# A change to a kernel

A Trainium2 kernel in Tile. Each change is traced through the code before it is run; then its result is given, and at the end why.

## The inputs

From the reference program:

~~~python
D_MODEL = 1024
BATCH = 1
SEQ = 256
DEPTH = 2
CTX_LEN = 256
GRID_W = 64
N_HEADS = 8
QK_NOPE_DIM = 128
QK_ROPE_DIM = 64
V_HEAD_DIM = 128
Q_LORA_RANK = 256
KV_LORA_RANK = 256
ROPE_BASE = 10000.0
Q_BLOCK = 128
MLA_SCALE = (QK_NOPE_DIM + QK_ROPE_DIM) ** -0.5
MLA_WIDTH = N_HEADS * V_HEAD_DIM
S5_WIDTH = 1024
S5_GROUP = 16
S5_GROUPS = S5_WIDTH // S5_GROUP
S5_STATE = 64
DT_MIN = 1e-3
DT_MAX = 1e-1
D_FF = 2816
FFN_RESIDUAL_WEIGHT = 0.5
N_ADA = 9
EPS = 1e-6
IN_SPLITS = (Q_LORA_RANK, KV_LORA_RANK, QK_ROPE_DIM, S5_WIDTH, D_MODEL)
IN_COLS = Q_LORA_RANK + KV_LORA_RANK + QK_ROPE_DIM + S5_WIDTH + 2 * D_MODEL
kernel_name = "hybrid_mla_s5_macaron_dit"
~~~

The reference program's inputs, by name, type and shape:

~~~text
x: float32 [1, 256, 1024]
c: float32 [1, 1024]
ctx: float32 [1, 256, 1024]
c_ctx: float32 [1024]
ada_w: float32 [2, 1024, 9216]
ada_b: float32 [2, 9216]
norm_pre: float32 [2, 3, 1024]
norm_post: float32 [2, 3, 1024]
ffn_w_gate: float32 [2, 2, 1024, 2816]
ffn_w_up: float32 [2, 2, 1024, 2816]
ffn_w_down: float32 [2, 2, 2816, 1024]
w_in: float32 [2, 1024, 3648]
q_norm: float32 [2, 256]
w_uq: float32 [2, 256, 1536]
kv_norm: float32 [2, 256]
w_ukv: float32 [2, 256, 2048]
w_o_mla: float32 [2, 1024, 1024]
s5_a_re: float32 [2, 2, 64, 64]
s5_a_im: float32 [2, 2, 64, 64]
s5_log_dt: float32 [2, 2, 64]
s5_b_re: float32 [2, 2, 64, 64, 16]
s5_b_im: float32 [2, 2, 64, 64, 16]
s5_c_re: float32 [2, 2, 64, 16, 64]
s5_c_im: float32 [2, 2, 64, 16, 64]
s5_d: float32 [2, 1024]
glu_w: float32 [2, 1024, 1024]
glu_b: float32 [2, 1024]
w_o_s5: float32 [2, 1024, 1024]
w_out: float32 [2, 1024, 1024]
~~~

## The kernel

This version passes the check below. Parts that the changes do not touch are left out, as marked.

~~~python
from contextlib import ExitStack
import numpy as np
import concourse.bass as bass
import concourse.tile as tile
from concourse import mybir
F32 = mybir.dt.float32
F32R = mybir.dt.float32r
I32 = mybir.dt.int32
AF = mybir.ActivationFunctionType
ALU = mybir.AluOpType
PSUM = bass.MemoryType.PSUM
DRAM = bass.MemoryType.DRAM
L = 2
D = 1024
TOK = 512
NB = 8
FF_SEGS = (5, 5, 4, 4, 4)
LEAD = 4
LATE_A, LATE_B, LATE_C, URGENT = 50, 0, 300, 500
SCALE = float((128 + 64) ** -0.5)
EPS = 1e-6
TEMPS = ("sq", "bc", "pn", "po", "rs", "sg", "rp", "adr")
SLOTS, HALVES, S5_SLOTS = 42, 12, 22
MAGIC = 12582912.0
def _ap(t, extra, dims):
    a = t if isinstance(t, bass.AP) else t[:]
    return bass.AP(tensor=a.tensor, offset=a.offset + extra, ap=[list(a.ap[0])] + [list(d) for d in dims])
def _f(t):
    return t.bitcast(F32)
def _ffn_plan():
    segs, b0 = [], 0
    for n in FF_SEGS:
        segs.append(list(range(b0, b0 + n)))
        b0 += n
    plan = [("gu", 0, b) for b in segs[0]]
    for i in range(1, len(segs)):
        lead = segs[i][:1] if i < len(segs) - 1 else segs[i]
        plan += [("gu", i, b) for b in lead]
        plan.append(("dn", i - 1, None))
        plan += [("gu", i, b) for b in segs[i][len(lead):]]
    plan.append(("dn", len(segs) - 1, None))
    return segs, plan
class Trunk:
    def __init__(self, tc, ctx, io):
        self.tc = tc
        self.nc = tc.nc
        self.io = io
        self.n = 0
        pool = lambda name, **kw: ctx.enter_context(tc.tile_pool(name=name, bufs=1, **kw))
        self.cp = pool("consts")
        self.xp = pool("resid")
        self.wp = pool("weights")
        self.bp = pool("blocks")
        self.pp = pool("psum", space=PSUM)
        self.dp = pool("scratch", space=DRAM)
        self.now = 0.0
        self.fillers = []
    def name(self, p):
        self.n += 1
        return f"{p}{self.n}"
    def const(self, shape, dt=F32, name="c"):
        return self.cp.tile(shape, dt, name=self.name(name))
    def blk(self, n=512, dt=F32, name="b"):
        if n <= 256 and name in TEMPS:
            return self.bp.tile([128, 256], dt, name=self.name(name), tag="half", bufs=HALVES)[:, 0:n]
        return self.bp.tile([128, 512], dt, name=self.name(name), tag="slot", bufs=SLOTS)[:, 0:n]
    def sblk(self, n=512, dt=F32, name="b"):
        return self.bp.tile([128, 512], dt, name=self.name(name), tag="s5", bufs=S5_SLOTS)[:, 0:n]
    def sm(self, n, dt=F32, tag="sm"):
        return self.bp.tile([128, n], dt, name=self.name(tag), tag=f"{tag}{n}", bufs=2 if n >= 64 else 6)
    def acc(self):
        return self.pp.tile([128, 512], F32, name=self.name("acc"), tag="acc", bufs=3)
    def aux(self):
        return self.pp.tile([128, 512], F32, name=self.name("aux"), tag="aux", bufs=2)
    def wide(self):
        return self.pp.tile([128, 1024], F32, name=self.name("wide"), tag="wide", bufs=1)
    def add_filler(self, gen, interval, delay=0.0, late=0):
        def lowered():
            while True:
                with self.tc.high_priority(-late):
                    d = next(gen, 0)
                if d == 0:
                    return
                yield d
        self.fillers.append([self.now + delay, interval, lowered() if late else gen, gen])
    def tick(self, ns):
        self.now += ns
        for f in list(self.fillers):
            while f[0] <= self.now:
                try:
                    d = next(f[2])
                except StopIteration:
                    self.fillers.remove(f)
                    break
                f[0] += f[1] if d is None else d
    def drain(self, gen=None):
        for f in list(self.fillers):
            if gen is None or f[3] is gen:
                for _ in f[2]:
                    pass
                self.fillers.remove(f)
    RAW, SPL = 5, 4
    LA_S, LA_D = 4, 8
    def set_stream(self, items):
        self.chunks = [(src[:, c:min(c + 512, n)], min(512, n - c), hold)
                       for src, n, hold in items for c in range(0, n, 512)]
        self.count = [-(-n // 512) for _, n, _ in items]
        self.i_raw = self.i_spl = self.i_get = self.i_item = 0
        self.raws, self.spls = {}, {}
    def _pump(self, extra=0):
        nc = self.nc
        tgt_s = min(self.i_get + self.LA_S + 2 * extra, len(self.chunks))
        tgt_d = min(self.i_get + self.LA_D + 2 * extra, len(self.chunks))
        while self.i_spl < tgt_s or self.i_raw < tgt_d:
            if self.i_raw < tgt_d and self.i_raw < self.i_spl + self.RAW:
                src, n, _ = self.chunks[self.i_raw]
                t = self.wp.tile([128, 512], F32, name=self.name("raw"), tag="raw", bufs=self.RAW)
                nc.sync.dma_start(t[:, 0:n], src)
                self.raws[self.i_raw] = t
                self.i_raw += 1
            elif self.i_spl < tgt_s:
                _, n, hold = self.chunks[self.i_spl]
                r = self.raws.pop(self.i_spl)[:, 0:n]
                if hold:
                    hi, lo = self.blk(n, F32R, "whh"), self.blk(n, F32R, "whl")
                else:
                    hi, lo = (self.wp.tile([128, 512], F32R, name=self.name(t), tag=t, bufs=self.SPL)[:, 0:n]
                              for t in ("whi", "wlo"))
                nc.scalar.activation(hi, r, AF.Copy)
                (nc.gpsimd if hold else nc.vector).tensor_tensor(lo, r, _f(hi), op=ALU.subtract)
                self.spls[self.i_spl] = hi, lo
                self.i_spl += 1
            else:
                break
    def wget(self):
        self._pump()
        n = self.count[self.i_item]
        w = [self.spls.pop(self.i_get + i) for i in range(n)]
        self.i_get += n
        self.i_item += 1
        return w
    def mm3(self, out, w, u, rhs, start, stop, shared=False):
        nc = self.nc
        w, u = w[u // 4], u % 4
        hi, lo = w[0][:, u * 128:u * 128 + 128], w[1][:, u * 128:u * 128 + 128]
        rh, rl = rhs
        nc.tensor.matmul(out, hi, rh, start=start, stop=False, skip_group_check=shared)
        nc.tensor.matmul(out, hi, rl, start=False, stop=False, skip_group_check=shared)
        nc.tensor.matmul(out, lo, rh, start=False, stop=stop, skip_group_check=shared)
    def gemm(self, out, w, rhs, u0=0):
        for k, r in enumerate(rhs):
            self.mm3(out, w, u0 + k, r, k == 0, k == len(rhs) - 1)
    def split(self, src, n=512, hi=None, lo=None, scale=None):
        hi = self.blk(n, F32R, "hi") if hi is None else hi
        lo = self.blk(n, F32R, "lo") if lo is None else lo
        self.nc.scalar.activation(hi, src, AF.Copy)
        self.nc.vector.tensor_tensor(lo, src, _f(hi), op=ALU.subtract)
        return hi, lo
    def part(self, t, h):
        if t.shape[-1] == 256:
            return t.rearrange("p (s k) -> p s k", s=8)
        return t.rearrange("p (s h k) -> p s h k", s=8, h=2)[:, :, h, :]
    def flat(self, t):
        return t.rearrange("p (s k) -> p s k", s=8)
    def region(self, r, n=1):
        return self.misc[:, 128 + 64 * r:128 + 64 * (r + n)]
    def stat(self, r, w, q):
        for j in range(4):
            self.nc.tensor.matmul(self.region(r)[32 * j:32 * j + 32], w, q[:, 64 * j:64 * j + 64],
                                  start=False, stop=False, skip_group_check=True)
# ... lines 171 to 184 left out
    def rstd(self, r, width, n=1):
        v = self.blk(64 * n, name="rs")
        self.nc.vector.tensor_scalar(v, self.region(r, n), 1.0 / width, EPS, op0=ALU.mult, op1=ALU.add)
        return self.rsqrt(v)
    def spread(self, p, y):
        p = self.aux()[:, 0:256] if p is None else p
        for j in range(4):
            self.nc.tensor.matmul(p[:, 64 * j:64 * j + 64], self.ident[:, 32 * j:32 * j + 1].to_broadcast([128, 128]),
                                  y, start=True, stop=True)
        return p
    def squares(self, src):
        q = self.blk(256, name="sq")
        self.nc.scalar.activation(self.flat(q) if len(src.shape) == 3 else q, src, AF.Square)
        return q
    def close(self, l, s, i, h, po, fast):
        G, G2 = self.gcoef[l, s]
        c = i * 2 + h
        q = self.squares(po)
        xy = self.blk(256, name="sq")
        e = self.nc.vector if fast else self.nc.gpsimd
        e.tensor_tensor(self.flat(xy), self.part(self.x[i][:], h), po, op=ALU.mult)
        self.stat(3 * h, self.ones, q)
        self.stat(3 * h + 1, G2[:, c:c + 1].to_broadcast([128, 32]), q)
        self.stat(3 * h + 2, G[:, c:c + 1].to_broadcast([128, 32]), xy)
    ADA_AHEAD = 4
    def ada_gen(self, units):
        nc = self.nc
        pieces = [(l, m, h, kt) for l, m in units for h in range(2) for kt in range(8)]
        tiles = {}
        nxt = 0
        def load(upto):
            nonlocal nxt
            while nxt < min(upto, len(pieces)):
                l, m, h, kt = pieces[nxt]
                w = (self.blk(512, name="aw") if nxt < 32 else
                     self.bp.tile([128, 512], F32, name=self.name("aw"), tag="aw", bufs=self.ADA_AHEAD))
                c = m * 1024 + h * 512
                nc.sync.dma_start(w, self.io["ada_w"][l, kt * 128:(kt + 1) * 128, c:c + 512])
                tiles[nxt] = w
                nxt += 1
        tail = []
        def finish(l, m, h, row):
            tp = self.aux()[:, 0:128]
            nc.tensor.transpose(tp, row, self.ident)
            c = m * 8 + h * 4
            nc.vector.tensor_tensor(_ap(self.mods[l], c * 2, [[2, 4], [1, 2]]), _ap(tp, 0, [[32, 4], [1, 2]]),
                                    _ap(self.adab, l * 72 + c, [[1, 4], [0, 2]]), op=ALU.add)
            if h == 1:
                self.have[l, m] = True
# ... lines 234 to 250 left out
    def modv(self, l, m):
        return self.mods[l][:, m * 16:(m + 1) * 16]
    def make_coef(self, l, s):
        nc = self.nc
        while not all(self.have.get((l, m)) for m in (3 * s, 3 * s + 1)):
            next(self.ada)
        A = self.const([128, 16], name="cA")
        g = self.npre[:, (l * 3 + s) * 8:(l * 3 + s) * 8 + 8].unsqueeze(2).to_broadcast([128, 8, 2])
        v = self.modv(l, 3 * s + 1).rearrange("p (b r) -> p b r", r=2)
        o = A.rearrange("p (b r) -> p b r", r=2)
        nc.vector.tensor_scalar(o, v, 1.0, None, op0=ALU.add)
        nc.vector.tensor_tensor(o, o, g, op=ALU.mult)
        self.coef[l, s] = (A, self.modv(l, 3 * s))
    def make_gcoef(self, l, s, weight):
        nc = self.nc
        while not self.have.get((l, 3 * s + 2)):
            next(self.ada)
        G = self.const([128, 16], name="cG")
        g = self.npost[:, (l * 3 + s) * 8:(l * 3 + s) * 8 + 8].unsqueeze(2).to_broadcast([128, 8, 2])
        v = self.modv(l, 3 * s + 2).rearrange("p (b r) -> p b r", r=2)
        o = G.rearrange("p (b r) -> p b r", r=2)
        nc.vector.tensor_tensor(o, v, g, op=ALU.mult)
        if weight != 1.0:
            nc.vector.tensor_scalar(G, G, weight, None, op0=ALU.mult)
        G2 = self.const([128, 16], name="cG2")
        nc.vector.tensor_tensor(G2, G, G, op=ALU.mult)
        self.gcoef[l, s] = G, G2
    def lead(self, nrm, evac):
        ws = []
        halves = (1,) if nrm.xonly else (0, 1)
        for h in halves:
            banks = None
            for k in range(NB):
                with self.tc.high_priority(URGENT):
                    nrm.block(h, k)
                if banks is None:
                    banks = [self.acc() for _ in range(LEAD // 2)]
                rhs = tuple(self.part(t, h) for t in nrm.h[k])
                for j in range(LEAD):
                    if len(ws) == j:
                        ws.append(self.wget())
                    c = j % 2 * 256
                    self.mm3(banks[j // 2][:, c:c + 256], ws[j], k, rhs, k == 0 and c == 0, k == NB - 1, True)
                self.now += LEAD * 345
            for j in range(LEAD // 2):
                evac(h, j, banks[j])
    def fill_ada(self, n):
        for _ in range(n):
            if next(self.ada, 0) == 0:
                return
    def gated(self, sg, pg, pu, out):
        nc = self.nc
        nc.scalar.activation(sg, pg, AF.Silu)
        nc.vector.tensor_tensor(sg, sg, pu, op=ALU.mult)
        nc.scalar.activation(out[0], sg, AF.Copy)
        nc.vector.tensor_tensor(out[1], sg, _f(out[0]), op=ALU.subtract)
    def ffn(self, l, f, xonly, nrm, nxt):
        nc = self.nc
        n = 256 if xonly else 512
        pu = 1.35 * n
        s = 0 if f == 0 else 2
        y = [None] * NB
        segs, plan = _ffn_plan()
        g = {}
        def evac(h, j, bank):
            if j not in g:
                g[j] = self.blk(n, F32R, "hi"), self.blk(n, F32R, "lo")
            sg = self.flat(self.blk(256, name="sg"))
            self.gated(sg, self.flat(bank[:, 0:256]), self.flat(bank[:, 256:512]), [self.part(t, h) for t in g[j]])
        self.lead(nrm, evac)
        hh = nrm.h
        for kind, si, b in plan[LEAD // 2:]:
# ... lines 323 to 334 left out
            u = 0
            for ob in range(NB):
                po = self.acc()[:, 0:n]
                for k in range(len(seg)):
                    if u % 8 == 0:
                        w = self.wget()
                    self.mm3(po, w, u % 8, g[seg[k]], k == 0, k == len(seg) - 1)
                    u += 1
                if si == 0:
                    y[ob] = self.blk(n, name="y")
                    nc.scalar.activation(y[ob], po, AF.Copy)
                    if ob == 0:
                        self.gate = y[ob][:, 0:1]
                else:
                    nc.vector.tensor_tensor(y[ob], y[ob], po, op=ALU.add)
                self.tick(len(seg) * pu)
        self.make_gcoef(l, s, 0.5)
        out = nxt(y)
        ws = []
        for h in ((1,) if xonly else (0, 1)):
            u = 0
            for ob in range(NB):
                po = self.acc()[:, 0:256]
                for k in range(len(seg)):
                    if u // 8 == len(ws):
                        ws.append(self.wget())
                    rhs = tuple(self.part(t, h) for t in g[seg[k]])
                    self.mm3(po, ws[u // 8], u % 8, rhs, k == 0, k == len(seg) - 1)
                    u += 1
                yv = self.part(y[ob], h)
                nc.vector.tensor_tensor(yv, yv, self.flat(po), op=ALU.add)
                self.close(l, s, ob, h, yv, ob > 5)
                self.now += len(seg) * 345
                if h == 1:
                    self._pump(ob // 2 + 1)
            with self.tc.high_priority(URGENT):
                out.chain(h)
        return out
    def mixer(self, l, last, nrm, nxt):
        nc = self.nc
        xo = last
        n = 256 if xo else 512
        U = 1.35 * 512
        Un = 1.35 * n
        def perm(t):
            return t.rearrange("p (s h k) -> p h s k", s=8, h=2)
        def xcols(t):
            return perm(t)[:, 1]
# ... lines 383 to 387 left out
        def store_u(b):
            nc.gpsimd.dma_start(self.u_dram[l][b].rearrange("s p k -> p s k"),
                                ut.pop(b).rearrange("p (s k) -> p s k", s=8))
            self.u_ready = b + 1
        def evac(hf, j, bank):
            for i in range(2):
                b = 2 * j + i
                if hf == 0:
                    ut[b] = self.blk(name="u")
                nc.scalar.activation(self.part(ut[b], hf), self.flat(bank[:, i * 256:i * 256 + 256]), AF.Copy)
                if hf == 1:
                    store_u(b)
# ... lines 400 to 423 left out
            def fin():
                rs = self.rstd(r0, 256, nn // 256)
                nc.vector.memset(self.region(r0, nn // 256), 0.0)
                bc = self.aux()[:, 0:nn]
                for c in range(0, nn, 256):
                    self.spread(bc[:, c:c + 256], rs[:, c // 4:c // 4 + 64])
                out = []
                for b in range(2):
                    nc.vector.scalar_tensor_tensor(raw[b], raw[b], gcol[:, l * 2 + b:l * 2 + b + 1], bc,
                                                   op0=ALU.mult, op1=ALU.mult)
                    out.append(self.split(raw[b], nn))
                return out
# ... lines 436 to 458 left out
        def reload(j, b):
            t = self.blk(n, name="sgr")
            nc.gpsimd.dma_start(t, self.sig_dram[l][j, b, :, 0:n])
            return t
# ... lines 463 to 465 left out
        def load_y(b):
            yv, uv = self.blk(n, name="ys"), self.blk(n, name="ur")
            kk = n // 8
            ys = self.y_dram[l][b].rearrange("s p k -> p s k")[:, :, 0:kk]
            us = self.u_dram[l][b].rearrange("s p k -> p s k")[:, :, k0:64]
            nc.gpsimd.dma_start(yv.rearrange("p (s k) -> p s k", s=8), ys)
            nc.gpsimd.dma_start(uv.rearrange("p (s k) -> p s k", s=8), us)
            yu[b] = yv, uv
        def gelu(b):
            yv, uv = yu.pop(b)
            nc.vector.scalar_tensor_tensor(yv, uv, self.sd[:, l * 8 + b:l * 8 + b + 1], yv, op0=ALU.mult, op1=ALU.add)
            nc.scalar.activation(uv, yv, AF.Gelu_apprx_tanh)
            z.append(uv)
# ... lines 479 to 509 left out
        mm = []
        for b in range(NB):
# ... lines 512 to 514 left out
            p = self.acc()
            self.gemm(p[:, 0:n], w, zz)
            sg = sgs.pop(b)
            nc.vector.tensor_tensor(sg, sg, p[:, 0:n], op=ALU.mult)
            nc.vector.tensor_tensor(sg, sg, m1[b], op=ALU.add)
            mm.append(self.split(sg, n))
            self.tick(8 * Un)
        self.make_gcoef(l, 1, 1.0)
        y = [self.blk(n, name="y") for _ in range(NB)]
        out = nxt(y)
        whole = NB if xo else 4
        for b in range(whole):
            w = self.wget()
            p = self.acc()
            self.gemm(p[:, 0:n], w, mm)
            nc.scalar.activation(y[b], p[:, 0:n], AF.Copy)
            for hf in ((1,) if xo else (0, 1)):
                self.close(l, 1, b, hf, self.part(y[b], hf), xo and b > 5)
            if xo and b >= 4:
                self._pump(b - 3)
            self.tick(8 * Un)
        if xo:
            with self.tc.high_priority(URGENT):
                out.chain(1)
            return out
        ws = []
        for hf in (0, 1):
            for b in range(whole, NB):
                if hf == 0:
                    ws.append(self.wget())
                p = self.acc()[:, 0:256]
                self.gemm(p, ws[b - whole], [tuple(self.part(t, hf) for t in m) for m in mm])
                yv = self.part(y[b], hf)
                nc.scalar.activation(yv, self.flat(p), AF.Copy)
                self.close(l, 1, b, hf, yv, b > 5)
                self.now += 8 * 345
                if hf == 1:
                    self._pump(b - whole + 1)
            with self.tc.high_priority(URGENT):
                out.chain(hf)
        return out
    def rope(self, t):
        nc = self.nc
        p = self.aux()[:, 0:256]
        nc.tensor.matmul(p, self.rot, t, start=True, stop=True)
        r = self.blk(256, name="rp")
        nc.vector.tensor_tensor(r, self.sin, p, op=ALU.mult)
        nc.vector.tensor_tensor(t, t, self.cos, op=ALU.mult)
        nc.vector.tensor_tensor(t, t, r, op=ALU.add)
# ... lines 564 to 608 left out
        def score(p, qs, kv, j, c, nk):
            (qh, ql), st = qs[0][j], qs[1][j]
            kh, kl = kv[0][j]
            a = slice(0, 64) if j == 0 else slice(64, 128)
            ks = slice(0, nk)
            nc.tensor.matmul(p, qh[:, c], kh[:, ks], start=True, stop=False)
            nc.tensor.matmul(p, qh[:, c], kl[:, ks], start=False, stop=False)
            nc.tensor.matmul(p, ql[:, c], kh[:, ks], start=False, stop=False)
            nc.tensor.matmul(p, st[:, c], krh[:, ks], start=False, stop=False)
            nc.tensor.matmul(p, st[a, c], krl[a, ks], start=False, stop=True)
        def softmax(p, nk):
            mx, ss = self.sm(1, tag="mx"), self.sm(1, tag="ss")
            nc.vector.tensor_reduce(mx, p, axis=mybir.AxisListType.X, op=ALU.max)
            nc.vector.tensor_scalar(mx, mx, -SCALE, None, op0=ALU.mult)
            e = self.blk(nk, name="pr")
            nc.scalar.activation(e, p, AF.Exp, bias=mx, scale=SCALE, accum_out=ss)
            nc.vector.reciprocal(ss, ss)
            nc.vector.tensor_scalar(e, e, ss, None, op0=ALU.mult)
            return e
        parts = (1,) if xo else (1, 0)
        def scores(qs, kv, j):
            out = {}
            for half in parts:
                nk = 512 if half else 256
                for t in range(2):
                    p = self.acc()[:, 0:nk]
                    c0 = (x0 if half else 0) + t * 128
                    score(p, qs, kv, j, slice(c0, c0 + 128), nk)
                    out[half, t] = softmax(p, nk)
            return out
# ... lines 639 to 684 left out
    def cmul(self, ore, oim, are, aim, bre, bim, tmp):
        v = self.nc.vector.tensor_tensor
        v(ore, are, bre, op=ALU.mult)
        v(tmp[0], aim, bim, op=ALU.mult)
        v(ore, ore, tmp[0], op=ALU.subtract)
        v(oim, are, bim, op=ALU.mult)
        v(tmp[1], aim, bre, op=ALU.mult)
        v(oim, oim, tmp[1], op=ALU.add)
    def s5_tables(self, l):
        nc = self.nc
        v = nc.vector
        W = 192
# ... lines 697 to 703 left out
        are, aim, ldt = prm[:, 0:W], prm[:, W:2 * W], prm2
        tt = [self.sblk(512, name="ta") for _ in range(8)]
        T = [t[:, i * W:(i + 1) * W] for t in tt for i in range(2)][:15]
        x, th, kf, r, q, tw, em, ex, u, u2, s, c, sh, omc, sn = T
        nc.scalar.activation(ldt, ldt, AF.Exp)
        v.tensor_tensor(x, are, ldt, op=ALU.mult)
# ... lines 710 to 750 left out
        v.tensor_tensor(inv, are, are, op=ALU.mult)
# ... lines 752 to 755 left out
        v.tensor_tensor(f1, nr, are, op=ALU.mult)
# ... lines 757 to 759 left out
        v.tensor_tensor(f2, ni, are, op=ALU.mult)
# ... lines 761 to 767 left out
        A = slice(0, 64)
# ... lines 769 to 773 left out
        pc, ps = [cs[:, A]], [sn[:, A]]
# ... lines 775 to 782 left out
        def ladder(cols):
            tc_, ts_ = self.sblk(512, name="lc"), self.sblk(512, name="ls")
            w1, w2 = self.sblk(512, name="w1"), self.sblk(512, name="w2")
            C, S, W1, W2 = (t.rearrange("p (c j) -> p c j", j=8) for t in (tc_, ts_, w1, w2))
            v.memset(C[:, :, 0:1], 1.0)
            v.memset(S[:, :, 0:1], 0.0)
            for m, (a, b) in zip((1, 2, 4), cols):
                bb = [t.unsqueeze(2).to_broadcast([128, 64, m]) for t in (a, b)]
                self.cmul(C[:, :, m:2 * m], S[:, :, m:2 * m], C[:, :, 0:m], S[:, :, 0:m], bb[0], bb[1],
                          (W1[:, :, 0:m], W2[:, :, 0:m]))
            return tc_, ts_
        E = {}
# ... lines 795 to 798 left out
        X = {}
        tmp = [self.sblk(512, name="xt") for _ in range(2)]
        V = lambda t: t.rearrange("p (c j) -> p c j", j=8)
# ... lines 802 to 828 left out
        B = slice(64, 192)
# ... lines 830 to 834 left out
    def s5_build(self, l):
# ... lines 836 to 839 left out
        X, F, E = self.s5t["X"], self.s5t["F"], self.s5t["E"]
# ... lines 841 to 843 left out
        def later(n, fn):
            queue.append([n, fn])
        def step():
            due = []
            for q in queue:
                q[0] -= 1
                if q[0] <= 0:
                    due.append(q)
            for q in due:
                queue.remove(q)
                q[1]()
        def load(b):
            t = [self.sblk(k, name="pa") for k in (512, 512, 256)]
            for i, k in enumerate((512, 512, 256)):
                nc.sync.dma_start(t[i], self.io["s5b"][l, b, :, i * 512:i * 512 + k])
            return t
        VE = lambda t: t.rearrange("p (c a b) -> p c a b", a=8, b=8)
# ... lines 861 to 875 left out
        for b in range(NB):
# ... lines 877 to 890 left out
                nxt = load(b + 1)
            step()
            yield
            kp = self.wide()
            c0 = self.sblk(256, name="c0")
            nc.vector.tensor_scalar(c0, pa[:, 256:512], self.sgn, None, op0=ALU.mult)
            def kernels(PT, half, stg=stg, kp=kp, c0=c0):
                for j in (2 * half, 2 * half + 1):
                    def mm(col, n, ops):
                        for i, (d, gi, rhs) in enumerate(ops):
                            nc.tensor.matmul(kp[32 * j:32 * j + 32, col:col + n],
                                             bz[:, d * 256 + gi * 32:d * 256 + gi * 32 + 32], rhs,
                                             start=(i == 0), stop=(i == len(ops) - 1))
                    gs = (2 * j, 2 * j + 1)
                    mm(0, 112, [(1, g, PT[1][:, (g % 4) * 128 + 16:(g % 4) * 128 + 128]) for g in gs])
                    mm(112, 16, [(d, g, c0[:, d * 128 + g * 16:d * 128 + g * 16 + 16]) for d in range(2) for g in gs])
                    mm(128, 112, [(0, g, PT[0][:, (g % 4) * 128:(g % 4) * 128 + 112]) for g in gs])
                for d in range(2):
                    o = 2048 + d * 1024 + half * 512
                    nc.gpsimd.dma_start(stg[:, o:o + 512], PT[d])
            def kout(b=b, kp=kp):
                kb = self.sblk(240, name="kb")
                nc.scalar.activation(kb, kp[:, 0:240], AF.Copy)
                later(1, lambda: nc.gpsimd.dma_start(self.k_dram[l][b], kb))
            for half in range(2):
                PT = {}
                for d in range(2):
                    P, W = self.sblk(512, name="P"), self.sblk(512, name="PW")
# ... lines 919 to 934 left out
            V = lambda t: t.rearrange("p (a s c) -> p a s c", a=4, s=8)
            for d in range(2):
# ... lines 937 to 941 left out
                for ri, (x1, y1, x2, y2, op) in enumerate(((fr, br, fi, bi, ALU.subtract), (fr, bi, fi, br, ALU.add))):
# ... lines 943 to 945 left out
                    v(o, o, w, op=op)
                    def tr(o=o, d=d, ri=ri, stg=stg):
                        p = self.aux()
                        for a in range(4):
                            nc.tensor.transpose(p[:, a * 128:(a + 1) * 128], o[:, a * 128:(a + 1) * 128], self.ident)
                        m = self.sblk(512, name="m1")
                        nc.scalar.activation(m, p, AF.Copy)
                        later(1, lambda: nc.gpsimd.dma_start(stg[:, (d * 2 + ri) * 512:(d * 2 + ri + 1) * 512], m))
# ... lines 954 to 959 left out
    def s5_run(self, l, xo):
# ... lines 961 to 964 left out
        V = lambda t: t.rearrange("p (c j) -> p c j", j=64)
        def rev(t, off, x_only=False):
            if x_only:
                return _ap(t, off + 63, [[-1, 32]])
            return _ap(t, off + 31, [[32, 2], [-1, 32]])
        def load_m(b):
            t = [self.sblk(512, name="m1l") for _ in range(6)]
            for i in range(6):
                c = i * 512 if i < 4 else 2048 + i * 512
                nc.sync.dma_start(t[i], self.stg[l][b][:, c:c + 512])
            return t
        def load_p(b):
            t = [self.sblk(512, name="pl") for _ in range(4)]
            for i in range(4):
                nc.sync.dma_start(t[i], self.stg[l][b][:, 2048 + i * 512:2560 + i * 512])
            tt = self.bp.tile([128, 1024], F32, name=self.name("tt"), tag="tt", bufs=1)
            kd = self.k_dram[l][b]
            for s in range(8):
                src = bass.AP(tensor=kd.tensor, offset=kd.offset + (7 - s) * 16, ap=[[240, 16], [16 * 240, 8], [1, 128]])
                nc.sync.dma_start(tt[16 * s:16 * s + 16].rearrange("p (g c) -> p g c", g=8), src)
            return t, tt
        def load_u(b):
            uc = self.sblk(512, name="uc")
            nc.gpsimd.dma_start(uc, self.u_dram[l][b].rearrange("s (c g) k -> (s c) (g k)", c=16))
            return uc
# ... lines 990 to 1002 left out
        def store(b, py):
            yo = self.sblk(8 * kk, name="yo")
            nc.scalar.activation(yo, py[:, 0:8 * kk], AF.Copy)
            dst = self.y_dram[l][b].rearrange("s (c g) k -> (s c) g k", c=16)[:, :, 0:kk]
            nc.gpsimd.dma_start(dst, yo.rearrange("p (g k) -> p g k", g=8))
        m_next = load_m(0)
        while self.u_ready < 1:
# ... lines 1010 to 1013 left out
        for b in range(NB + 1):
            if prev is not None:
                store(prev[0], readout(*prev))
                prev = None
# ... lines 1018 to 1020 left out
            uc = u_next
            m1 = m_next
            ec, es = m1[4:6]
            ps = self.wide()
            for a in range(4):
                for d in range(2):
                    for ri in range(2):
                        c0 = a * 256 + d * 128 + ri * 64
                        for g2 in range(2):
                            off = (a * 2 + g2) * 64
                            rhs = uc[:, off:off + 64] if d == 0 else rev(uc, off)
                            lhs = m1[d * 2 + ri][:, a * 128 + g2 * 64:a * 128 + g2 * 64 + 64]
                            nc.tensor.matmul(ps[64 * g2:64 * g2 + 64, c0:c0 + 64], lhs, rhs, start=True, stop=True)
            pf, tt = load_p(b)
            yield
            pv = ps.rearrange("p (c r j) -> p c r j", r=2, j=64)
            sr, si = pv[:, :, 0, :], pv[:, :, 1, :]
            t1, t2, t3, t4 = (self.sblk(512, name="t") for _ in range(4))
            v(V(t1), V(ec), sr, op=ALU.mult)
            v(V(t2), V(es), si, op=ALU.mult)
            v(t1, t1, t2, op=ALU.add)
            yield
            v(V(t3), V(ec), si, op=ALU.mult)
            v(V(t4), V(es), sr, op=ALU.mult)
            v(t3, t3, t4, op=ALU.subtract)
            R = t2
            nc.scalar.activation(V(R), _ap(self.s5c["r8"], 8 * b, [[1, 8], [0, 64]]), AF.Copy)
# ... lines 1048 to 1051 left out
            w1, w2 = (self.sblk(512, name="w") for _ in range(2))
            nc.vector.tensor_tensor_scan(w1, R, t1, 0.0, op0=ALU.mult, op1=ALU.add)
            nc.vector.tensor_tensor_scan(w2, R, t3, 0.0, op0=ALU.mult, op1=ALU.add)
            yield
            if b + 1 < NB:
# ... lines 1057 to 1059 left out
            X = [self.sblk(512, name="X") for _ in range(2)]
            for t in X:
                nc.gpsimd.memset(V(t)[:, :, 0:1], 0.0)
            v(t1, w1, ec, op=ALU.mult)
            v(t2, w2, es, op=ALU.mult)
            v(t3, w1, es, op=ALU.mult)
            yield
            v(t4, w2, ec, op=ALU.mult)
            for ri, (a_, b_, op) in enumerate(((t1, t2, ALU.subtract), (t3, t4, ALU.add))):
                for g2 in range(2):
                    pr = slice(64 * g2, 64 * g2 + 64)
                    v(V(X[g2])[64 * ri:64 * ri + 64, :, 1:64], V(a_)[pr][:, :, 0:63], V(b_)[pr][:, :, 0:63], op=op)
                if ri == 0:
                    yield
            yield
            yield
            prev = (b, X, uc, pf, tt)
    def stream(self):
        io = self.io
        items = []
        add = lambda src, n, hold=False: items.append((src, n, hold))
        for l in range(L):
            def ffn(f):
                gu, dn = io["w_gu"], io["w_dn"]
                segs, plan = _ffn_plan()
                for i, (kind, si, b) in enumerate(plan):
                    if kind == "gu":
                        for j in range(2):
                            add(gu[l, f, b, j], 1024, i < LEAD // 2)
                    else:
                        for i in range(len(segs[si])):
                            add(dn[l, f, segs[si][0] + i], 1024, si == len(segs) - 1 and not (l == L - 1 and f == 1))
            ffn(0)
            for b in range(29):
                add(io["w_in"][l, b], 1024, b < LEAD)
            for g in range(4):
                add(io["w_q"][l, g], 768)
                add(io["w_kv"][l, g], 1024)
            for m in range(4):
                for b in range(8):
                    add(io["w_sq"][l, m, b], 1024, m == 3 and b >= 4 and l < L - 1)
            ffn(1)
        return items
    def run(self):
        nc, io = self.nc, self.io
        ld = lambda shape, src, name: self._ld(shape, src, name)
        cvec = ld([128, 8, 2], io["cvec"], "cvec")
        self.silu = self.const([128, 8, 32])
        nc.vector.memset(self.silu, 0.0)
        nc.scalar.activation(self.silu[:, :, 0:2], cvec, AF.Silu)
        self.misc = self.pp.tile([128, 512], F32, name="misc", tag="misc", bufs=1)
# ... lines 1111 to 1127 left out
        self.x = [self.xp.tile([128, 512], F32, name=f"x{i}") for i in range(NB)]
        self.sgn = ld([128, 1], io["sgn"], "sgn")
        dr = lambda shape, nm: [self.dp.tile(shape, F32, name=f"{nm}{l}") for l in range(L)]
# ... lines 1131 to 1138 left out
        for i in range(NB):
            self.fill_ada(2)
            nc.sync.dma_start(self.x[i], io["x"][i])
            with self.tc.high_priority(-4000):
                next(bld)
        nrm = Norm(self, None, (0, 0), None, False)
        for i in range(NB):
            for h in range(2):
                self.stat(3 * h, self.ones, self.squares(self.part(self.x[i][:], h)))
        for h in range(2):
            nc.vector.tensor_scalar(self.ve[h], self.region(3 * h), D * EPS, None, op0=ALU.add)
            nc.vector.memset(self.region(3 * h), 0.0)
            nrm.chain(h)
        self.fill_ada(8)
        self._pump(2)
        self.make_coef(0, 0)
        self.rot = ld([128, 128], io["rot"], "rot")
        self.cos = ld([128, 256], io["cos"], "cos")
# ... lines 1157 to 1163 left out
        for l in range(L):
# ... lines 1165 to 1167 left out
            def to_mixer(y):
                self.drain(bld)
                self.s5t = None
                self.make_coef(l, 1)
                return Norm(self, (l, 0), (l, 1), y, False)
            def to_ffn2(y):
                self.make_coef(l, 2)
                return Norm(self, (l, 1), (l, 2), y, xo)
            def to_next(y):
                if xo:
                    return Norm(self, (l, 2), None, y, True, io["out"])
                self.make_coef(l + 1, 0)
                return Norm(self, (l, 2), (l + 1, 0), y, False)
            nrm = self.ffn(l, 0, False, nrm, to_mixer)
            nrm = self.mixer(l, xo, nrm, to_ffn2)
            if not xo:
                bld = self.s5_build(l + 1)
                self.gate = None
                self.add_filler(bld, 6000.0, 1000.0, LATE_C)
            nrm = self.ffn(l, 1, xo, nrm, to_next)
        for i in range(NB):
            nrm.block(1, i)
    def _ld(self, shape, src, name):
        t = self.const(shape, name=name)
        self.nc.sync.dma_start(t, src)
        return t
class Norm:
    def __init__(self, T, post, pre, y, xonly, out=None):
        self.T, self.post, self.pre, self.y, self.xonly, self.out = T, post, pre, y, xonly, out
        self.h = [None] * NB
        self.bc = {}
        self.bank = None
    def chain(self, h):
        T, v = self.T, self.T.nc.vector
        if self.bank is None:
            self.bank = T.wide()
        c = 512 * (h if not self.xonly else 0)
        b1, b2 = self.bank[:, c:c + 256], self.bank[:, c + 256:c + 512]
        self.bc[h] = T.flat(b1), T.flat(b2)
        if self.post is not None:
            r = T.rstd(3 * h, D)
            T.spread(b1, r)
            if self.pre is not None:
                a = T.blk(64, name="rs")
                v.tensor_tensor(a, r, T.region(3 * h + 1), op=ALU.mult)
                v.scalar_tensor_tensor(a, T.region(3 * h + 2), 2.0, a, op0=ALU.mult, op1=ALU.add)
                v.tensor_tensor(a, a, r, op=ALU.mult)
                v.tensor_tensor(T.ve[h], T.ve[h], a, op=ALU.add)
            v.memset(T.region(3 * h, 3), 0.0)
        if self.pre is not None:
            w = T.blk(64, name="rs")
            v.tensor_scalar(w, T.ve[h], D * EPS, 1.0 / D, op0=ALU.max, op1=ALU.mult)
            T.spread(b2, T.rsqrt(w))
    def block(self, h, i):
        T, nc = self.T, self.T.nc
        b1, b2 = self.bc[h]
        xv = T.part(T.x[i][:], h)
        c = i * 2 + h
        if self.post is not None:
            G = T.gcoef[self.post][0]
            t = T.flat(T.blk(256, name="po"))
            nc.vector.scalar_tensor_tensor(t, T.part(self.y[i], h), G[:, c:c + 1], b1, op0=ALU.mult, op1=ALU.mult)
            (nc.vector if i < 2 else nc.gpsimd).tensor_tensor(xv, xv, t, op=ALU.add)
        if self.out is not None:
            nc.sync.dma_start(self.out[i].rearrange("p (s k) -> p s k", s=8), xv)
        if self.pre is None:
            return
        A, B = T.coef[self.pre]
        if self.h[i] is None:
            n = 256 if self.xonly else 512
            self.h[i] = T.blk(n, F32R, "hhi"), T.blk(n, F32R, "hlo")
        hi, lo = (T.part(t, h) for t in self.h[i])
        t, w = (T.flat(T.blk(256, name="pn")) for _ in range(2))
        nc.vector.tensor_tensor(t, xv, b2, op=ALU.mult)
        nc.scalar.activation(hi, t, AF.Identity, bias=B[:, c:c + 1], scale=A[:, c:c + 1])
        nc.scalar.activation(w, t, AF.Identity, bias=B[:, c:c + 1], scale=A[:, c:c + 1])
        nc.vector.tensor_tensor(lo, w, _f(hi), op=ALU.subtract)
def build(tc, io):
    with ExitStack() as ctx:
        Trunk(tc, ctx, io).run()
def _cols(v):
    v = np.asarray(v)
    return np.ascontiguousarray(np.moveaxis(v.reshape(-1, 128), 0, 1))
def _tok(a):
    return np.asarray(a).reshape(32, 8, 8, 128).transpose(2, 3, 1, 0)
def _chan(a, axis):
    a = np.asarray(a)
    s = a.shape
    a = a.reshape(s[:axis] + (8, 8, 16) + s[axis + 1:])
    return np.swapaxes(a, axis + 1, axis + 2).reshape(s)
def _blocks(w):
    k, m = w.shape
    return np.asarray(w).reshape(k // 128, 128, m // 128, 128).transpose(2, 1, 0, 3).reshape(m // 128, 128, k)
# ... lines 1261 to 1270 left out
    gu = np.stack([a["ffn_w_gate"], a["ffn_w_up"]], axis=2)
    o["w_gu"] = gu.reshape(L, 2, 2, 8, 128, 22, 128).transpose(0, 1, 5, 2, 4, 3, 6).reshape(L, 2, 22, 2, 128, 1024)
    dn = a["ffn_w_down"].reshape(L, 2, 22, 128, 8, 128)
    parts, k0 = [], 0
    for seg in FF_SEGS:
# ... lines 1276 to 1283 left out
        wi.append(_blocks(np.concatenate([_chan(u, 1), cq, ckv, kr, kr, gm, gs], axis=1)))
# ... lines 1285 to 1287 left out
        wq.append(np.concatenate([nope, rope], axis=2))
# ... lines 1289 to 1291 left out
        wkv.append(np.concatenate([kn, vv], axis=2))
# ... lines 1293 to 1308 left out
    b1, b2 = st(bs)
# ... lines 1310 to 1328 left out
def kernel(**inputs):
# ... lines 1330 to 1332 left out
    arrays, io = {}, {}
    for k, v in layout(inputs).items():
        arrays[f"in_{k}_dram"] = v
        io[k] = nc.dram_tensor(f"in_{k}_dram", v.shape, mybir.dt.from_np(v.dtype), kind="ExternalInput").ap()
    io["out"] = nc.dram_tensor("out_0_dram", (8, 128, 256), F32, kind="ExternalOutput").ap()
# ... lines 1338 to 1343 left out
~~~

## The check

Each version is built for the chip and then run in the instruction-level simulator with its race detector on. The run must end, and the outputs must be finite and agree with the reference within bounds. A version can fail by a data race, a semaphore race, a deadlock, NaN or inf, wrong values, a read of memory that it has not written, or a refusal by the build. The simulator fills memory that was never written with NaN and refuses most reads of bytes that still belong to an earlier tile. Tile gives a tile its slot at its first write; tiles of one tag take their slots in the order in which the code first writes them, while other ready work may be reordered; a deadlock over slots is found when the kernel is built.

## Change 1, to the kernel above

~~~diff
--- before.py
+++ after.py
@@ -69,11 +69,9 @@
     def sm(self, n, dt=F32, tag="sm"):
         return self.bp.tile([128, n], dt, name=self.name(tag), tag=f"{tag}{n}", bufs=2 if n >= 64 else 6)
     def acc(self):
-        return self.pp.tile([128, 512], F32, name=self.name("acc"), tag="acc", bufs=3)
+        return self.pp.tile([128, 512], F32, name=self.name("acc"), tag="acc", bufs=5)
     def aux(self):
         return self.pp.tile([128, 512], F32, name=self.name("aux"), tag="aux", bufs=2)
-    def wide(self):
-        return self.pp.tile([128, 1024], F32, name=self.name("wide"), tag="wide", bufs=1)
     def add_filler(self, gen, interval, delay=0.0, late=0):
         def lowered():
             while True:
@@ -891,7 +889,7 @@
                 nxt = load(b + 1)
             step()
             yield
-            kp = self.wide()
+            kp = self.acc()
             c0 = self.sblk(256, name="c0")
             nc.vector.tensor_scalar(c0, pa[:, 256:512], self.sgn, None, op0=ALU.mult)
             def kernels(PT, half, stg=stg, kp=kp, c0=c0):
@@ -1021,11 +1019,12 @@
             uc = u_next
             m1 = m_next
             ec, es = m1[4:6]
-            ps = self.wide()
+            pss = [self.acc() for _ in range(2)]
             for a in range(4):
+                ps = pss[a // 2]
                 for d in range(2):
                     for ri in range(2):
-                        c0 = a * 256 + d * 128 + ri * 64
+                        c0 = a % 2 * 256 + d * 128 + ri * 64
                         for g2 in range(2):
                             off = (a * 2 + g2) * 64
                             rhs = uc[:, off:off + 64] if d == 0 else rev(uc, off)
@@ -1033,15 +1032,17 @@
                             nc.tensor.matmul(ps[64 * g2:64 * g2 + 64, c0:c0 + 64], lhs, rhs, start=True, stop=True)
             pf, tt = load_p(b)
             yield
-            pv = ps.rearrange("p (c r j) -> p c r j", r=2, j=64)
-            sr, si = pv[:, :, 0, :], pv[:, :, 1, :]
+            pv = [ps.rearrange("p (c r j) -> p c r j", r=2, j=64) for ps in pss]
+            def rotate(o, e, ri):
+                for i, ps in enumerate(pv):
+                    v(V(o)[:, 4 * i:4 * i + 4], V(e)[:, 4 * i:4 * i + 4], ps[:, :, ri, :], op=ALU.mult)
             t1, t2, t3, t4 = (self.sblk(512, name="t") for _ in range(4))
-            v(V(t1), V(ec), sr, op=ALU.mult)
-            v(V(t2), V(es), si, op=ALU.mult)
+            rotate(t1, ec, 0)
+            rotate(t2, es, 1)
             v(t1, t1, t2, op=ALU.add)
             yield
-            v(V(t3), V(ec), si, op=ALU.mult)
-            v(V(t4), V(es), sr, op=ALU.mult)
+            rotate(t3, ec, 1)
+            rotate(t4, es, 0)
             v(t3, t3, t4, op=ALU.subtract)
             R = t2
             nc.scalar.activation(V(R), _ap(self.s5c["r8"], 8 * b, [[1, 8], [0, 64]]), AF.Copy)
@@ -1196,13 +1197,10 @@
         self.T, self.post, self.pre, self.y, self.xonly, self.out = T, post, pre, y, xonly, out
         self.h = [None] * NB
         self.bc = {}
-        self.bank = None
     def chain(self, h):
         T, v = self.T, self.T.nc.vector
-        if self.bank is None:
-            self.bank = T.wide()
-        c = 512 * (h if not self.xonly else 0)
-        b1, b2 = self.bank[:, c:c + 256], self.bank[:, c + 256:c + 512]
+        bank = T.acc()
+        b1, b2 = bank[:, 0:256], bank[:, 256:512]
         self.bc[h] = T.flat(b1), T.flat(b2)
         if self.post is not None:
             r = T.rstd(3 * h, D)
~~~

### Trace

1. Hunks in order.
- `acc` goes from 3 to 5 bufs. `wide` (one 1024-column tile, two banks) is deleted.
- `s5_build`: `kp` becomes an `acc` tile of 512 columns.
- `s5_run`: one 1024-column `ps` becomes `pss`, two `acc` tiles. The column base changes to `a % 2 * 256 + d * 128 + ri * 64`.
- `s5_run`: the multiplies by `sr`/`si` become `rotate`, two half-width multiplies per call.
- `Norm`: the shared `self.bank` goes, and each `chain(h)` takes its own `acc` tile, b1 in columns 0:256 and b2 in 256:512.

2. PSUM space. Before: acc 3 + aux 2 + wide 2 + misc 1 = 8 banks. After: 5 + 2 + 1 = 8. The Trainium skill's PSUM page gives 8 banks of 2 KiB per partition, so the total fits exactly. The old sum also leaves no room for an unseen PSUM tag.

3. Remaining users of `wide`. The printed calls were `kp = self.wide()`, `ps = self.wide()` and `T.wide()`, and all three are replaced. Parts of `attention`, `readout` and others are left out, so nothing is claimed for them.

4. Does `kp` fit in one bank? `kernels` writes columns 0:112, 112:128 and 128:240 on partitions `32 * j` for j = 0..3, and `kout` reads `kp[:, 0:240]`. All 240 columns are written in all four quadrants, within 512. Each `mm` group opens with `start=(i == 0)` and closes before the next opens, so clearing the quadrant's bits harms no open group.

5. Column map of `pss`.
- a=0, d=0, ri=0: tile 0, column 0, chunk 0.
- a=1, d=1, ri=1: tile 0, column 256+128+64 = 448, chunk 3, r=1.
- a=2, d=0: tile 1, column 0, global chunk 4.
- a=3, d=1, ri=1: tile 1, column 448, global chunk 7.
- The old global chunk was `a*2 + d`. The new one is `4*i + (a%2)*2 + d` with i = a//2, which is the same number.
- Each tile is filled over 0:512 in both 64-partition halves (g2 = 0, 1), so no NaN is left.

6. `rotate` shapes. `ps.rearrange("p (c r j) -> p c r j", r=2, j=64)` on 512 columns gives c=4, so `ps[:, :, ri, :]` is [128, 4, 64]. `V(o)[:, 4*i:4*i+4]` and `V(e)[:, 4*i:4*i+4]` are [128, 4, 64]. The output is SBUF, with one SBUF and one PSUM input on VectorE, so only one tensor input comes from PSUM. `v` is already called in this form on the old lines. `pv` is rebound each trip and all four `rotate` calls run in that trip, so no stale closure arises. Pairings: t1 = ec·sr, t2 = es·si, t3 = ec·si, t4 = es·sr, as before. `R = t2` is written after `v(t1, t1, t2, op=ALU.add)`.

7. `Norm` banks. Was state shared between `chain(0)` and `chain(1)` beyond the tile? The old offset c = 512*h put each half in its own bank, and `self.bc[h]` keeps both views. For the first norm, `post is None`: b1 is never written, and `block` reads b1 only when `self.post is not None`. For the last, `pre is None`: b2 is unwritten, and `block` returns before reading it. `spread` writes four runs of 64, all 256 columns, with 128-column weights and so all 128 partitions. Each matmul is a complete group, and its start clears bits, not b1's data.

8. Do slots form a cycle? Live `acc` tiles are counted in the code's order. In the `ffn` tail, `po` is 1 during h=0. Then `chain(0)` holds A while eight `po` tiles pass in turn, then `chain(1)` holds B. `lead` h=0 takes banks C and D: four live. The A readers `block(0, 0..7)` are traced before `evac(0, ...)`, which frees C and D. `lead` h=1 then holds B plus two. The peak is four without a filler.

9. With the build filler suspended: `s5_build(l + 1)` is added before `ffn(l, 1, ...)`, and `to_next` does not drain it, so one `kp` may be half written. The peak is kp + A + B + C + D = 5, exactly `bufs=5`. No `tick` runs inside `lead` (it uses `self.now +=`), so no second filler tile appears there. At startup, even if `next(bld)` eight times left one `kp`, then with A, B and two lead banks it would again be 5. Could two `kp` tiles overlap? The `queue` order of `kernels` and `kout` is partly left out. The old single `wide` slot forced each `kp` to be released before the next one's first write, though a schedule may reorder toward that, so this is a residual doubt and not a finding.

10. The mixer. `to_mixer` drains `bld` before the new norm's chains, so `kp` is gone. In the mixer's `lead`, A, B and two banks are live, and `s5_run` gets no tick. After it the norm banks are free. `s5_run` then holds two tiles across its first two yields, up to the last `rotate`. The main line previously lived with three `acc` slots, so 3 + 2 = 5 still leaves its old room. Printed users such as `scores` take one `p`, consumed by `softmax` in the same trip. The attention's other accumulators are left out. `store(prev[0], readout(*prev))` comes at the next trip, after both `pss` tiles are read. `gelu` and the later gemms need the S5 output, so the scan is over before the mixer's closing chains.

11. Low priority against the ring order. In the build of `s5_build(l + 1)`, `kp` is written by work lowered by `LATE_C`, yet later `acc` tiles follow it. Can that close a loop? `kp`'s first write depends on P, c0 and bz tiles traced earlier, none on a later `acc`. A late producer costs time only. The build was already tied to the main line by `aux` (its `tr` and the main `spread`), so that form of coupling is not new.

12. Bank conflicts and races. `block` reads b1/b2 on VectorE while TensorE fills lead banks, which are different tiles and therefore different banks. Within a reused slot, Tile orders release and first write. Sharing one bank between b1 and b2 within a half existed before, and same-bank pairs of two engines are serialised. No hand-written semaphores are touched.

13. Weighing. Indices, shapes, written bytes and the bank total all close. The riskiest new access is `bank = T.acc()` in `chain`, held across the next tail and lead beside a suspended `kp`. It closes with a count of five against `bufs=5`, because `evac` follows each half's blocks and `lead` never ticks. What remains is a slot deadlock from overlaps in unseen lines. The forecast is that the version passes.

Verdict before the run: it passes the check (chance of passing: 80 in 100).

### Result

The version deadlocked.

~~~text
DeadlockException: Deadlock detected!
Tile whl2652_12624 (needed by I-12626, InstTensorTensor from kernel.py::128) is waiting for a slot of tag 'slot' of pool 'blocks' (bufs=42); all of that tag's slots are held by hi2495_11843, hi2505_11888, hi2515_11933, hi2525_11978, hi2535_12023, hi2545_12068, hi2554_12111, hi2563_12154, lo2496_11844, lo2506_11889, lo2516_11934, lo2526_11979, lo2536_12024, lo2546_12069, lo2555_12112, lo2564_12155, whh2610_12385, whh2613_12391, whh2621_12455, whh2624_12461, whh2630_12509, whh2633_12515, whh2639_12563, whh2642_12569, whh2648_12617, whh2651_12623, whl2611_12386, whl2614_12392, whl2622_12456, whl2 [cut]
Tile raw2669_12754 (needed by I-12755, InstDMACopy from kernel.py::116) is waiting for a slot of tag 'raw' of pool 'weights' (bufs=5); all of that tag's slots are held by raw2632_12513, raw2638_12561, raw2641_12567, raw2647_12615, raw2650_12621.
If the tiles on a line above must be live at the same time, raise bufs= for their tag or give some of them another tag.
  line 1336, in kernel: with tile.TileContext(nc, schedule_with_timeline_sim=True) as tc:
~~~

## Trying a fix

The message stops whl2652 in `slot` (42 bufs). Eight hi and eight lo tiles of `mm`, ten whh and, as the names imply, nine whl make 35. The list is cut; the other seven are likely `y[0..6]`. At `b == 7`, `wget` looks two chunks past the held `w_sq` blocks, so 16 + 20 + 8 = 44 tiles come due before `y[7]` is in. Before the change, hf=1 gemms ran ahead on the three `acc` slots and freed `ws[0]`. Now `bank = T.acc()` of `chain(0)` stands before them in `acc`, and its first write needs the sums closed over `y[7]`: a cycle. The raw line only follows from it. A repair can let `y[7]` in without hf=1; deferring that lookahead needs 40 slots and no memory. The printed `ffn` tail writes all `y` earlier, so it lacks the slip.

~~~diff
--- before.py
+++ after.py
@@ -131,6 +131,6 @@
             else:
                 break
-    def wget(self):
-        self._pump()
+    def wget(self, extra=0):
+        self._pump(extra)
         n = self.count[self.i_item]
         w = [self.spls.pop(self.i_get + i) for i in range(n)]
@@ -540,5 +540,5 @@
             for b in range(whole, NB):
                 if hf == 0:
-                    ws.append(self.wget())
+                    ws.append(self.wget(-1 if b == NB - 1 else 0))
                 p = self.acc()[:, 0:256]
                 self.gemm(p, ws[b - whole], [tuple(self.part(t, hf) for t in m) for m in mm])
~~~

With `extra=-1` the split target at `b == 7` is `i_get + 2`, which still covers the block asked for. `y[7]` then makes 16 + 16 + 8 = 40 of 42, `chain(0)` gets its sums, and hf=1 follows. The `ffn` weights are first split at `_pump(1)`, when `ws[0]` is about to be freed. The remaining risk is another coupling through `acc` in the second `ffn`, with a suspended `kp`, or in left-out lines; the count there is five of five. Chance of passing: 80 in 100.

The patched version passed the check.

The run confirms that deferring one lookahead breaks the cycle: the build now orders every instruction and the outputs hold; the patched version was not run on a chip. It cures the fault and keeps every part of the change. Given up is the prefetch of two weight chunks, and two raw loads, at `b == 7`. That the seven remaining holders are `y[0..6]` stays likely, not shown. No other printed place needs mending.

## Why change 1 failed

Tiles of one tag are first written in code order, the rule stated with the check, so a tile whose first write must wait holds back all later tiles of its tag, even while slots are free. `bank = T.acc()` in `chain(0)` is such a tile: its first write, `T.spread(b1, r)`, needs sums over the first half of all eight `y`.

Before the change `self.bank = T.wide()` stood in a queue of its own, and the second-half gemms used `acc` freely. The passing kernel already asked `slot` for more than it had and was saved by that early release of `ws[0]`.

On a chip. The build stops while the instructions are being ordered, so no program exists and nothing reaches a chip.

The trace in hindsight. Step 8 asked "Do slots form a cycle?" but counted only live `acc` tiles, and only through the `ffn` tail and `lead`. Step 10 reached the mixer and never walked its `for hf in (0, 1)` tail. Both took a peak within `bufs=5` to close the matter, yet five slots can be enough while the order of first writes blocks.

Step 11 raised ring order, but only for a late `kp`. It did not ask which later `acc` tiles now stand behind `bank`, nor what its first write waits for. Step 13 then named `bank = T.acc()` as the riskiest access, but closed it with the count of five and left a slot deadlock only to unseen lines.

The printed code was enough: `LA_S = 4`, the `hold` flags in `stream` and `SLOTS = 42` show that `slot` overflows at `b = 7` unless a second-half gemm runs first.

To carry over. When a tile moves to another tag, list the tiles of that tag first written after it and check whether any of them must run to release a slot that its own first write depends on, through any other full tag. A peak count within `bufs` does not close this.
